# A change to a kernel

A Trainium2 kernel in Tile. Each change is traced through the code before it is run; then its result is given, and at the end why.

## The inputs

From the reference program:

~~~python
D_MODEL = 1024
BATCH = 1
SEQ = 256
DEPTH = 2
GRID_W = 64
CTX_LEN = 256
D_FF = ((8 * D_MODEL // 3 + 255) // 256) * 256
HALF_STEP = 0.5
N_MOD = 9
RMS_EPS = 1e-6
NEG_INF = -1e30
CONV_CH = D_MODEL // 4
CONV_K = 3
POOL_CH = D_MODEL // 4
POOL_WINDOWS = (2, 4, 8, 16)
POOL_GROUP = POOL_CH // 4
NA_HEAD_DIM = 64
NA_CH = D_MODEL // 2
NA_HEADS = NA_CH // NA_HEAD_DIM
NA_KH_MAX = 8
NA_KW = 16
NA_QC = 16
NA_KB = NA_QC + NA_KW - 1
D_MIX = CONV_CH + POOL_CH + NA_CH
OFF_B = CONV_CH
OFF_C = 2 * CONV_CH
OFF_P = 3 * CONV_CH
OFF_Q = 3 * CONV_CH + POOL_CH
OFF_K = OFF_Q + NA_CH
OFF_V = OFF_K + NA_CH
D_IN = OFF_V + NA_CH
DEPTH_2 = 1
D_MIX_2 = D_MODEL
RET_HEADS = 4
RET_DK = 128
RET_DV = 128
RET_CHUNK = 128
NSA_HEADS = 8
NSA_KV_GROUPS = 2
NSA_HPG = NSA_HEADS // NSA_KV_GROUPS
NSA_DH = 64
CMP_LEN = 32
CMP_STRIDE = 16
CMP_HID = 256
SEL_BLOCK = 64
SEL_TOPN = 16
WINDOW = 512
Q_BLOCK = 128
FORCED_SCORE = 1e9
ROPE_THETA = 10000.0
PEER_HEADS = 8
PEER_NKEYS = 128
def setup_inputs(seed=0):
    out = dict(first_inputs(seed))
    for name, value in second_inputs(seed + 1).items():
        if name != "x":
            out[name + "_2"] = value
    return out
def setup_inputs(seed=0):
    import zlib
    import numpy as np
    out = dict(_drawn_inputs(seed))
    spreads = {}
    factors = {'b_mod': 3.187,
     'norm_g': 4.059,
     'rpb': 8.0,
     'b_ada_2': 3.094,
     'g_norm_mix_2': 7.786,
     'pe_cmp_k_2': 8.0,
     'pe_cmp_v_2': 7.004,
     'w_cmp_k1_2': 3.443,
     'b_cmp_k1_2': 8.0,
     'w_cmp_k2_2': 3.182,
     'b_cmp_v1_2': 41.377,
     'g_norm_ffn_2': 6.626,
     'g_norm_final_2': 7.736}
    for name, (base, spread) in spreads.items():
        noise = np.random.default_rng([zlib.crc32(name.encode()), seed]).standard_normal(out[name].shape)
        drawn = base * np.exp(spread * noise) if base else spread * noise
        out[name] = __import__('jax').numpy.asarray(drawn.astype(out[name].dtype))
    for name, factor in factors.items():
        out[name] = (out[name] * factor).astype(out[name].dtype)
    return out
~~~

## The kernel

This version passes the check below. Parts that the changes do not touch are left out, as marked.

~~~python
from contextlib import ExitStack
import numpy as np
import concourse.bass as bass
import concourse.tile as tile
from concourse import mybir
F32 = mybir.dt.float32
F32R = mybir.dt.float32r
BF16 = mybir.dt.bfloat16
U32 = mybir.dt.uint32
AF = mybir.ActivationFunctionType
OP = mybir.AluOpType
AX = mybir.AxisListType
P = 128
S = 256
D = 1024
KD = D // P
# ... lines 17 to 26 left out
def shape_constants():
# ... lines 28 to 33 left out
    st = np.clip(qc - 8, 0, 48)
# ... lines 35 to 39 left out
    for g, w in enumerate((2, 4, 8, 16)):
# ... lines 41 to 84 left out
def lay_out(i):
# ... lines 86 to 94 left out
    def cols(v):
# ... lines 96 to 98 left out
    a["xin"] = ca(xx.reshape(2, S, KD, P).transpose(3, 0, 2, 1).reshape(P, 2 * KD * S))
    a["cv"] = np.stack([np.asarray(i["c"])[0], np.asarray(i["c_ctx"]), np.asarray(i["c_2"])[0]])
    a["cvt"] = ca(np.stack([np.asarray(i["c"])[0], np.asarray(i["c_ctx"])]).reshape(2, KD, P).transpose(2, 1, 0).reshape(P, 2 * KD))
    a["wmod0"] = ca(np.asarray(i["w_mod"])[0][:, :2 * D].reshape(KD, P, 2 * D))
    a["wmod"] = ca(np.asarray(i["w_mod"]).transpose(0, 2, 1).reshape(2, 72, P, D))
    a["wada"] = ca(np.asarray(i["w_ada_2"])[0].T.reshape(48, P, D))
    a["bmod"] = cols(i["b_mod"])
    a["bada"] = cols(np.asarray(i["b_ada_2"])[0])
    a["gn"] = np.concatenate([cols(i["norm_g"]), cols(i["final_g"]), cols(np.asarray(i["g_norm_mix_2"])[0]),
                              cols(np.asarray(i["g_norm_ffn_2"])[0])], 1)
    w1 = fm(np.asarray(i["ffn_w_in"]).reshape(4, D, 2 * DFF)).reshape(4, 2, NF, P, D)
    a["w1"] = ca(w1.transpose(0, 2, 1, 3, 4).reshape(4, 2 * NF, P, D))
    a["w2"] = fm(np.asarray(i["ffn_w_out"]).reshape(4, DFF, D))
# ... lines 112 to 123 left out
    a["pools"] = cols(i["pool_scale"])
# ... lines 125 to 132 left out
    a["win2t"] = ca(np.concatenate([vs, vw, gt], 1).reshape(KD, P, 280).transpose(1, 0, 2).reshape(P, KD * 280))
# ... lines 134 to 140 left out
    a["bc1"] = cols(np.stack([np.asarray(i["b_cmp_k1_2"])[0], np.asarray(i["b_cmp_v1_2"])[0]]))
# ... lines 142 to 145 left out
    a["wdn"] = ca(np.asarray(i["peer_down_2"])[0].reshape(P, P, KD, P).transpose(1, 3, 2, 0).reshape(P, P, D))
    a["wup"] = np.asarray(i["peer_up_2"])[0].reshape(P, P, D)
    a["gfin"] = np.asarray(i["g_norm_final_2"])[0] if np.asarray(i["g_norm_final_2"]).ndim > 1 else np.asarray(i["g_norm_final_2"])
    a["gfin"] = a["gfin"].reshape(1, D)
    a["con1"] = np.concatenate(list(CON1.values()), 1)
    a["conb"] = np.concatenate(list(CONB.values()), 1)
    a["con2"] = np.concatenate(list(CON2.values()), 1)
    return a
RG_YIELD = (1,)
MIX2_ORDER = [(s[0], int(s[1])) for s in "r0 q0 q1 c0 q2 c1 c2 q3 c3 c4 r1 c5 c6 c7 r2 r3".split()]
# ... lines 156 to 162 left out
class Stream:
    def __init__(self, nc, ahead, split_ahead):
        self.nc, self.units, self.pos, self.loaded, self.done = nc, [], 0, 0, 0
# ... lines 166 to 168 left out
        self.last = {}
        self.busy = 0
        self.held = False
    def add(self, label, ap, split=True):
        self.units.append((label, ap, ap.shape[-1], split))
    def ring(self, start, raw, hl):
        self.rings.append((start, raw, hl))
    def index(self, *label):
        return [u[0] for u in self.units].index(label)
    def free(self, which, u):
        return u < 0 or (u < self.done if which == 1 and self.units[u][3] else u < self.busy)
    def buf(self, i, which):
        r = [x for x in self.rings if x[0] <= i][-1][which]
        j = min(range(len(r)), key=lambda j: self.last.get((which, r[j][0]), -1))
        key = (which, r[j][0])
        if not self.free(which, self.last.get(key, -1)):
            return None
        self.last[key] = i
        return r[j][1]
    def load(self, upto):
        while self.loaded < min(upto, len(self.units)):
            i = self.loaded
            _, ap, n, _ = self.units[i]
            raw = self.buf(i, 1)
            if raw is None:
                return
            self.nc.sync.dma_start(raw[:, :n], ap)
            self.raws[i] = raw
            self.loaded += 1
    def split(self, upto):
        nc = self.nc
        while self.done < min(upto, len(self.units)):
            i = self.done
            self.load(i + 1)
            label, _, n, split = self.units[i]
            if i not in self.raws:
                return
            if split:
                hl = self.buf(i, 2)
                if hl is None:
                    return
                if hl.shape[-1] == SPLIT:
                    o = 8 if wide(label) else 0
                    hl = hl[:, o:o + 2048].rearrange("p (a n) -> p a n", a=2)
                raw = self.raws.pop(i)
                nc.scalar.activation(hl[:, 0, :n], raw[:, :n], AF.Copy)
                if i in (1, 2) or label[0] == "wdn" or (label[0] == "win2f" and label[1] > 7 or label[0] == "win2r" or label[:2] == ("winf", 1) and label[2] in (0, 4, 11) or label[0] == "wout2" and label[1] < 5):
                    nc.gpsimd.tensor_tensor(hl[:, 1, :n], raw[:, :n], hl[:, 0, :n].bitcast(F32), OP.subtract)
                else:
                    nc.vector.tensor_tensor(hl[:, 1, :n], raw[:, :n], hl[:, 0, :n].bitcast(F32), OP.subtract)
                self.hls[i] = hl
            self.done += 1
    def take(self, labels):
        self.busy = self.pos
        us = [self.next(*l, hold=True) for l in labels]
        return us
    def next(self, *label, hold=False):
        i = self.pos
        if not hold:
            self.busy = i
        assert self.units[i][0] == label, (self.units[i][0], label)
        self.pos += 1
        self.split(i + 1)
        assert self.done > i, (label, self.last, self.busy)
        if not self.held:
            self.split(i + 1 + self.split_ahead)
        self.load(i + 1 + self.ahead)
        if not self.units[i][3]:
            return self.raws.pop(i)
        return self.hls.pop(i)
def build(tc, I, out, dbg=None):
    with ExitStack() as ctx:
        Build(ctx, tc, I, out, dbg or {}).run()
class Build:
    def __init__(self, ctx, tc, I, out, dbg):
        self.ctx, self.tc, self.nc, self.I, self.out, self.dbg = ctx, tc, tc.nc, I, out, dbg
    def dump(self, name, ap):
        if name in self.dbg:
            self.nc.sync.dma_start(self.dbg[name], ap)
    def mm3(self, o, wh, wl, xh, xl, start, stop):
        mm = self.nc.tensor.matmul
# ... lines 250 to 266 stand in the diff
        return b
    def split2(self, dst, src):
        nc = self.nc
        nc.scalar.activation(dst[0], src, AF.Copy)
        nc.vector.tensor_tensor(dst[1], src, dst[0].bitcast(F32), OP.subtract)
    def run(self):
        nc, tc, ctx, I = self.nc, self.tc, self.ctx, self.I
        ctx.enter_context(tc.manual_schedule())
        base = ctx.enter_context(tc.tile_pool(name="base", bufs=1))
        psum = ctx.enter_context(tc.tile_pool(name="psum", bufs=1, space=bass.MemoryType.PSUM))
        self.bank = [psum.tile([P, 512], F32, name=f"bank{b}") for b in range(8)]
        self.X = base.tile([P, 2, KD, S], F32, name="X")
        self.Hh = base.tile([P, 2, KD, S], F32R, name="Hh")
        self.Hl = base.tile([P, 2, KD, S], F32R, name="Hl")
        raw = [base.tile([P, 1024], F32, name=f"raw{j}") for j in range(2)]
        base.tile([P, 56], F32, name="gap0")
        hl = [base.tile([P, SPLIT], F32R, name=f"hl{j}") for j in range(2)]
        self.con1 = base.tile([P, N1], F32, name="con1")
        self.mad2 = base.tile([P, 48], F32, name="mad2")
        self.half = base.tile([P, 4], F32, name="halfc")
        base.tile([P, 16], F32, name="gap1")
        self.sm = ctx.enter_context(tc.tile_pool(name="small", bufs=2))
        self.W = Stream(nc, 5, 3)
        self.plan()
        fb = ExitStack()
        fbp = fb.enter_context(tc.tile_pool(name="fb", bufs=1))
        self.G = fbp.tile([P, 2, 8, 512], F32R, name="G")
        self.Gh, self.Gl = self.G[:, 0], self.G[:, 1]
        self.raws = [("r0", raw[0]), ("r1", raw[1]), ("r2", fbp.tile([P, 1024], F32, name="raw2"))]
        fbp.tile([P, 56], F32, name="gap2")
        self.hls = [("h0", hl[0]), ("h1", hl[1])]
        self.hls += [(f"h{j}", fbp.tile([P, SPLIT], F32R, name=f"hl{j}")) for j in (2, 3)]
        W = self.W
        W.ring(0, self.raws, self.hls)
        cc = self.np_cc = base.tile([P, KD, 2], F32, name="cc")
        nc.sync.dma_start(cc.rearrange("p k c -> p (k c)"), I["cvt"])
        nc.sync.dma_start(self.con1, I["con1"])
        nc.vector.memset(self.half, -0.5)
        self.C = {k: self.con1[:, o:o + n] for k, (o, n) in OFF1.items()}
        self.ring = [0, 1, 2, 3, 4, 5]
        self.np = fb.enter_context(tc.tile_pool(name="norm", bufs=2))
        self.gn = self.np.tile([P, 72], F32, name="gn", bufs=1)
        nc.sync.dma_start(self.gn, I["gn"])
        with tc.tile_pool(name="mod", bufs=2) as mp:
            with tc.tile_pool(name="first", bufs=8) as self.fm:
                self.mods_setup(mp)
            self.first_block()
            self.need(2, 5)
        self.second_mix()
        self.peer(fb)
    def plan(self):
        I, W = self.I, self.W
        def ffn(l, w):
            n = 2 * l + w
            for fp, (f0, f1) in enumerate(FPARTS):
                for f in range(2 * f0, 2 * f1):
                    W.add(("w1", n, f), I["w1"][n, f])
                for d in range(8):
                    W.add(("w2", n, fp, d), I["w2"][n, d][:, f0 * P:f1 * P])
        for l in range(2):
            ffn(l, 0)
            for f in list(range(12, 16)):
                W.add(("winf", l, f), I["winf"][l, f])
            for k in range(4):
                W.add(("winv", l, k), I["winv"][l, k])
            for f in MIX_LINS[l]:
                W.add(("winf", l, f), I["winf"][l, f])
            for d in range(8):
                W.add(("wout", l, d), I["wout"][l, d])
            ffn(l, 1)
        w2t = I["win2t"].rearrange("p (k n) -> p k n", k=8)
        heads = lambda *fs: [W.add(("win2f", f), I["win2f"][f]) for f in fs]
        wide = lambda a, k: W.add(("win2r", a, k), I["win2r"][a, k])
        heads(4, 5, 6, 7)
        for k0, k1 in ((0, 3), (3, 6), (6, 8)):
            W.add(("win2t", k0), w2t[:, k0:k1].rearrange("p k n -> p (k n)"))
        for what, n in MIX2_ORDER:
            if what == "q":
                heads(n)
            elif what == "r":
# ... lines 347 to 362 left out
    def mods_setup(self, mp):
# ... lines 364 to 375 left out
        jobs = [(0, jt) for jt in range(72)] + [(1, jt) for jt in range(72)] + [(2, jt) for jt in range(48)]
        self.jobs, self.jload, self.jdone = jobs, 16, 16
        self.wm = {}
        self.rate, self.credit = 1.0, 0.0
    def first_mods(self):
        nc, I, W = self.nc, self.I, self.W
        cs = self.fm.tile([P, KD, 4], F32R, name="cs", bufs=1)
# ... lines 383 to 385 left out
        def x_in(a):
            nc.sync.dma_start(self.X[:, a].rearrange("p k t -> p (k t)"), I["xin"][:, a * KD * S:(a + 1) * KD * S])
# ... lines 388 to 390 left out
        for k in range(KD):
            w = self.fm.tile([P, 2 * D], F32, name=f"wn{k}", tag="w0", bufs=5)
            for h in range(1 if k < KD - 2 else 2):
                c = slice(0, 2 * D) if k < KD - 2 else slice(h * D, (h + 1) * D)
                nc.sync.dma_start(w[:, c], I["wmod0"][k][:, c])
            ws.append(w)
        W.load(3)
# ... lines 398 to 400 left out
        for d in range(KD):
            self.sq(d)
        self.stats(0)
        self.stats(1)
        for k in range(KD):
            for h in range(2):
                hl = parts[(2 * k + h) % 4]
                w = ws[k][:, h * D:(h + 1) * D]
                self.split2((hl[:, 0], hl[:, 1]), w)
                for n in range(2):
                    o = self.bank[2 * h + n][:4]
                    for a in range(2):
                        nc.tensor.matmul(o, cs[:, k], hl[:, a, n * 512:(n + 1) * 512], start=k + a == 0, stop=k == KD - 1 and a == 1)
            if k == 2:
                self.bcast(0)
                self.bcast(1)
        W.split(3)
        row = self.fm.tile([P, 2 * D], F32, name="row", tag="w0", bufs=5)[:4]
# ... lines 419 to 430 left out
        nc.vector.scalar_tensor_tensor(m[:, :, 8:], m[:, :, 8:], 1.0, self.gn[:, 0:8].unsqueeze(1).broadcast_to((P, 2, 8)),
                                       op0=OP.add, op1=OP.mult)
        W.load(6)
    def dot(self, l, jt, w):
        nc = self.nc
        junk = self.mp.tile([P, D], BF16, name=f"junk{l}_{jt}", tag="junk", bufs=1)
        if l == 2:
            outs = [(2, self.mad2[:, jt:jt + 1])]
        else:
            outs = [(c, self.mall[:, l, c, jt:jt + 1]) for c in ((0, 1) if l == 0 or jt < 40 else (0,))]
        for c, o in outs:
            nc.vector.scalar_tensor_tensor(junk, w, 1.0, self.cb[c], op0=OP.mult, op1=OP.mult, accum_out=o)
    def load_c(self, j, tag):
        nc = self.nc
        t = self.cb[j] = self.mp.tile([P, D], F32, name=f"cb{j}", tag=tag, bufs=1)
        nc.sync.dma_start(t, self.I["cv"][j:j + 1, :].broadcast_to((P, D)))
        return lambda: nc.scalar.activation(t, t, AF.Silu)
    def more(self, pool, end, n=2, stagger=False):
        W = self.W
        self.nmore = getattr(self, "nmore", 0) + 1
        new = [(f"m{self.nmore}_{j}", pool.tile([P, SPLIT], F32R, name=f"hm{self.nmore}_{j}", bufs=1)) for j in range(n)]
        e = W.index(*end)
        W.ring(W.done, self.raws, self.hls + new)
        if stagger:
            W.ring(e - 4, self.raws, self.hls)
            W.ring(e - 2, self.raws, new)
        W.ring(e, self.raws, self.hls)
    def tick(self):
        if self.jdone >= len(self.jobs):
            return
        self.credit += self.rate
        while self.credit >= 1.0:
            self.credit -= 1.0
            if self.jdone < len(self.jobs):
                self.job()
    def job(self):
        nc, mp, I = self.nc, self.mp, self.I
        while self.jload < min(self.jdone + 2, len(self.jobs)):
            l, jt = self.jobs[self.jload]
            t = mp.tile([P, D], F32, name=f"wm{l}_{jt}", tag="wm", bufs=2)
            nc.sync.dma_start(t, I["wada"][jt] if l == 2 else I["wmod"][l, jt])
            self.wm[self.jload] = t
            self.jload += 1
        while self.silu_c:
            self.silu_c.pop()()
        l, jt = self.jobs[self.jdone]
        w = self.wm.pop(self.jdone)
        self.jdone += 1
        if l == 2 and jt == 0:
            self.load_c(2, "cb1")()
        self.dot(l, jt, w)
        if jt % 8 == 7:
            self.finish_mod(l, jt // 8)
    def finish_mod(self, l, i):
        nc = self.nc
        if l < 2:
            for c in ((0, 1) if (l == 0 or i < 5) else (0,)):
                m = self.mall[:, l, c, i * 8:(i + 1) * 8]
                nc.vector.tensor_tensor(m, m, self.bmod[:, l, i * 8:(i + 1) * 8], OP.add)
                if i % 3 == 1:
                    g = self.gn[:, (l * 3 + i // 3) * 8:(l * 3 + i // 3 + 1) * 8]
                    nc.vector.scalar_tensor_tensor(m, m, 1.0, g, op0=OP.add, op1=OP.mult)
                if i in (2, 8):
                    nc.vector.tensor_scalar(m, m, 0.5, None, op0=OP.mult)
        else:
            m = self.mad2[:, i * 8:(i + 1) * 8]
            nc.vector.tensor_tensor(m, m, self.mada[:, i * 8:(i + 1) * 8], OP.add)
            if i in (1, 4):
                g = self.gn[:, 56:64] if i == 1 else self.gn[:, 64:72]
                nc.vector.scalar_tensor_tensor(m, m, 1.0, g, op0=OP.add, op1=OP.mult)
                if i == 1:
                    nc.vector.tensor_tensor(m, m, self.gn[:, 48:56], OP.mult)
    def need(self, l, i):
        last = (0, 72, 144)[l] + i * 8 + 8
        while self.jdone < last:
            self.job()
    def mod(self, l, c, i):
        self.need(l, i)
        if l == 2:
            return self.mad2[:, i * 8:(i + 1) * 8]
        return self.mall[:, l, c, i * 8:(i + 1) * 8]
    def norm(self, T, l, i):
        self.nT, self.nl, self.ni = T, l, i
        self.ndouble = l == 2 and i == 0
        self.nacc = self.np.tile([P, 512], F32, name="nacc", tag="nacc", bufs=1)
        self.nlast = self.np.tile([P, 512], F32, name="nlast", tag="nlast", bufs=1)
        self.nrow = {}
        self.nsq, self.nadd = [self.nlast], self.nc.gpsimd
# ... lines 519 to 528 stand in the diff
            if T == 512 and half is None:
                dst = dst.rearrange("p (a t) -> p a t", a=2)
            nc.scalar.activation(dst, x, AF.Square, scale=sc)
            if 0 < d < KD - 1:
                self.nadd.tensor_tensor(acc, last, acc, OP.add)
# ... lines 534 to 559 stand in the diff
        nc = self.nc
        nc.vector.tensor_scalar(ms, src, scale, EPS, op0=OP.mult, op1=OP.add)
        w = r.shape[-1]
        nc.gpsimd.tensor_tensor(r, ms, self.half[:, :w], OP.pow)
    def chunk(self, half, k):
        nc, T = self.nc, self.nT
        cond = half if T == 512 else 0
# ... lines 567 to 579 stand in the diff
        for k in range(k0, k1):
            nxt = self.chunk(half, k)
            if rest:
# ... lines 583 to 603 stand in the diff
                    if k == 5:
# ... lines 605 to 610 stand in the diff
        if step is None:
            self.tick()
        b = self.next_bank() if bank is None else bank
        for k in range(KD):
            xh, xl = self.h_(T, k)
            ks = slice(k * P, (k + 1) * P)
            self.mm3(self.bank_(b, T) if T == 256 else self.bank_(b, T).rearrange("p (a t) -> p a t", a=2),
                     u[:, 0, ks], u[:, 1, ks], xh, xl, k == 0, k == KD - 1)
            if step is not None:
                step(k)
        return b
    def tail(self, label, nk, T, gate, last=True, order=None, rest=None):
        nc = self.nc
        def evac(b, d, half):
            if half is None and T == 512:
                evac(b, d, 0)
# ... lines 627 to 633 stand in the diff
                if rest is not None and n < rest[1]:
                    next(rest[0], None)
                elif rest is not None:
                    for _ in rest[0]:
                        pass
                gh, gl = self.g_(T, k, half)
                for u, b in zip(us, bs):
# ... lines 641 to 647 stand in the diff
            if d0 >= nfull:
                break
            us = W.take([(*label, d) for d in range(d0, d1)])
            for d in late:
                self.sq(d)
            bs = [self.next_bank() for _ in us]
            run(us, bs, None, rest if d0 == 0 else None)
            if not last or d0 < 2:
                self.tick()
            for d, b in zip(range(d0, d1), bs):
# ... lines 658 to 672 stand in the diff
        W.load(W.pos + 6)
        self.sq(4)
        bs = [self.next_bank() for _ in us]
        for j, d in enumerate(range(5, 8)):
            run(us[j:j + 1], bs[j:j + 1], 0)
            evac(bs[j], d, 0)
            self.sq(d, 0)
        run(us[0:1], bs[0:1], 1)
        self.stats(0)
        run(us[1:2], bs[1:2], 1)
        evac(bs[0], 5, 1)
        self.sq(5, 1)
        self.bcast(0)
        self.chunks(0, 0, 4)
        run(us[2:3], bs[2:3], 1)
        evac(bs[1], 6, 1)
        self.sq(6, 1)
        evac(bs[2], 7, 1)
        self.sq(7, 1)
        self.chunks(0, 4, 6)
    def ffn(self, l, w, T, nxt, fp, early=False):
        nc = self.nc
        n = 2 * l + w
        i = 2 * w
        def glu(f, ba, bb):
            s = fp.tile([P, 512], F32, name="silu", tag="silu")[:, :T]
            nc.scalar.activation(s, self.bank_(ba, T), AF.Silu)
            nc.vector.tensor_tensor(s, s, self.bank_(bb, T), OP.mult)
            self.split2(self.g_(T, f), s)
        for fpi, (f0, f1) in enumerate(FPARTS):
            f = f0
            if fpi == 0:
                bs = self.group([("w1", n, j) for j in range(3)], T, early)
                glu(0, bs[0], bs[1])
                glu(1, bs[2], self.lin(("w1", n, 3), T))
                f = 2
            while f < f1:
                ba = self.lin(("w1", n, 2 * f), T)
                bb = self.lin(("w1", n, 2 * f + 1), T)
                glu(f - f0, ba, bb)
                f += 1
            last = fpi == 2
            if last:
                self.norm(T, *nxt)
            self.tail(("w2", n, fpi), f1 - f0, T, lambda c: self.mod(l, c, 3 * i + 2), last)
    def first_block(self):
        nc = self.nc
        self.chunks(0, 0, KD)
        X2 = self.X.rearrange("p a k t -> p (a k t)")
        mods = lambda l, i: lambda c: self.mod(l, c, i)
        with self.tc.tile_pool(name="f0", bufs=2) as fp:
            self.more(fp, ("winf", 0, 12), stagger=True)
            self.ffn(0, 0, 512, (0, 1), fp, early=True)
        self.dump("x_f0", X2)
        self.mixer(0, 512)
        with self.tc.tile_pool(name="f1", bufs=2) as fp:
            self.more(fp, ("winf", 1, 12), stagger=True)
            self.norm(512, 0, 2)
            self.tail(("wout", 0), 8, 512, mods(0, 5), order=MIX_ORDER[0])
            self.dump("x_m0", X2)
            self.ffn(0, 1, 512, (1, 0), fp)
            self.dump("x_l0", X2)
            self.ffn(1, 0, 512, (1, 1), fp)
        self.mixer(1, 256)
        with self.tc.tile_pool(name="f2", bufs=2) as fp:
            self.more(fp, ("win2f", 4))
            self.norm(256, 1, 2)
            self.tail(("wout", 1), 8, 256, mods(1, 5), order=MIX_ORDER[1])
            self.dump("x_m1", X2)
            self.ffn(1, 1, 256, (2, 0), fp)
    def mixer(self, l, T):
        nc, tc, I = self.nc, self.tc, self.I
        nseg = T // S
        ntt = T // P
        MH, ML = self.Gh, self.Gl
        with tc.tile_pool(name=f"mix{l}", bufs=2) as p:
            K = p.tile([P, 4, 512], F32, name="K", bufs=1)
            V = p.tile([P, 4, 512], F32, name="V", bufs=1)
            Q = p.tile([P, 4, T], F32, name="Q", bufs=1)
            conb = p.tile([P, NB], F32, name="conb", bufs=1)
# ... lines 753 to 764 left out
            bs.append(self.lin(("winf", l, 15), 512))
            for j, b in enumerate(bs):
                nc.scalar.activation(K[:, j], self.bank[b], AF.Copy)
            bs = [self.next_bank() for _ in range(4)]
            for kp in range(4):
                u = self.W.next("winv", l, kp)
                for k2 in range(2):
                    k = 2 * kp + k2
                    ks = slice(k2 * 512, (k2 + 1) * 512)
                    for t in range(4):
                        c = slice((t % 2) * P, (t % 2 + 1) * P)
                        hh, hl = self.Hh[:, t // 2, k, c], self.Hl[:, t // 2, k, c]
# ... lines 777 to 779 left out
                        nc.tensor.matmul(o, hl, u[:, 0, ks], start=False, stop=k == KD - 1)
            for t, b in enumerate(bs):
# ... lines 782 to 786 left out
            for j in range(4):
                for kind in ("x", "c") if T == 512 else ("x",):
                    for qt in range(2):
                        for h in (2 * j, 2 * j + 1):
                            items.append((kind, h, qt))
# ... lines 792 to 802 left out
            def pool_sums(pc, b):
# ... lines 804 to 812 left out
                hi = slice(64, P)
                lo = slice(0, 64)
                add(sa[:, :, 1:L], vp[:, :, 0:L - 1], vp[:, :, 1:L])
                q4 = hi if pc == 0 else slice(0, P)
# ... lines 817 to 824 left out
            def pool(pc):
                ic = C["icnt"][:, pc * S:(pc + 1) * S].unsqueeze(1).broadcast_to((P, nseg, S))
                def mean(sl, n):
                    sr, m = sums[pc][n], sums[pc][2]
                    nc.vector.tensor_tensor(m[sl, :, 8:S + 8], sr[sl, :, 8:S + 8], ic[sl], OP.mult)
# ... lines 830 to 832 left out
                todo.extend([lambda: mean(slice(0, 64), 1), lambda: mean(slice(64, P), 2), rest,
# ... lines 834 to 859 left out
            def gate(ci, t, bb):
                todo.extend([lambda: nc.vector.tensor_tensor(t["out"], t["out"], v3(self.bank_(bb, T)), OP.mult),
                             lambda: self.split2([v3(a) for a in self.g_(T, ci)], t["out"])])
            def lin(f, b):
                return self.lin(("winf", l, f), T, step, b)
            if T == 512:
# ... lines 866 to 870 left out
                gate(0, t, lin(2, 0))
# ... lines 872 to 874 left out
                todo.append(lambda: pool_in(1, b))
# ... lines 876 to 880 left out
                gate(1, t, bb)
            else:
# ... lines 883 to 887 left out
                todo.append(lambda: pool_in(1, b))
# ... lines 889 to 893 left out
                gate(0, t, lin(2, (0, 0)))
                bh = lin(1, (2, 0))
                t = conv(1, bh, lin(5, (2, 1)))
                gate(1, t, lin(3, (1, 0)))
# ... lines 898 to 901 left out
    def attention(self, l, p, C, Q, K, V, bias, items, T):
# ... lines 903 to 923 left out
        def score(i):
            for i in (i, i + 1):
                kind, h, qt = items[i]
                L = 512 if kind == "x" else 256
                pr = slice((h % 2) * 64, (h % 2) * 64 + 64)
# ... lines 929 to 932 left out
        def soft(i):
# ... lines 934 to 942 left out
            else:
                nc.vector.tensor_reduce(st[:, 0:1], o, axis=AX.X, op=OP.max)
# ... lines 945 to 962 left out
        def pv(i):
# ... lines 964 to 973 left out
            if i % 4 == 2:
                src = ot_b[:, q4 * 256:(q4 + 1) * 256]
                gh, gl = self.Gh[:, 4 + h // 2], self.Gl[:, 4 + h // 2]
                c0 = 256 if kind == "c" else 0
                self.split2((gh[:, c0:c0 + 256], gl[:, c0:c0 + 256]), src)
# ... lines 979 to 1002 left out
    def second_mix(self):
        nc, tc, I, W = self.nc, self.tc, self.I, self.W
        T = S
        with tc.tile_pool(name="mix2", bufs=1) as p:
            Xc = self.X[:, 1].rearrange("p k t -> p (k t)")
# ... lines 1008 to 1010 left out
            Xf = self.X.rearrange("p a k t -> p a (k t)")
            Hf = [H[:, 1].rearrange("p k t -> p (k t)").rearrange("p (a n) -> p a n", a=2) for H in (self.Hh, self.Hl)]
# ... lines 1013 to 1034 left out
            def rope(b, dst, kind, scale=1.0, out=None):
                src = p.tile([P, T], F32, name="rsrc", tag="rsrc", bufs=3)
                nc.scalar.activation(src, self.bank[b][:, :T], AF.Copy, scale=scale)
                def rest():
                    o = self.bank[self.next_bank()][:, :T] if out is None else out
# ... lines 1040 to 1044 left out
                late.append(rest)
# ... lines 1046 to 1054 left out
            def tokens(u, k, c0, n, o):
                for t in range(2):
                    hh, hl = [H[:, 0, k, t * P:(t + 1) * P] for H in (self.Hh, self.Hl)]
                    nc.tensor.matmul(o[t], hh, u[:, 0, c0:c0 + n], start=k == 0, stop=False)
                    nc.tensor.matmul(o[t], hh, u[:, 1, c0:c0 + n], start=False, stop=False)
                    nc.tensor.matmul(o[t], hl, u[:, 0, c0:c0 + n], start=False, stop=k == KD - 1)
# ... lines 1061 to 1066 left out
            IM = []
# ... lines 1068 to 1070 left out
            def blocks(kv):
                Y = p.tile([P, 2, T], F32, name=f"Y{kv}")
# ... lines 1073 to 1076 left out
                IM.append((p.tile([P, 16, 2, 15], F32, name=f"IM{kv}"), Y))
# ... lines 1078 to 1101 left out
            def second(kv, hid):
                o = ho[kv][:, 320:384]
                for g in range(2):
                    gs = slice(g * 64, (g + 1) * 64)
# ... lines 1106 to 1118 left out
            def hidden(kv):
                hs = p.tile([P, T], F32, name="rsrc", tag="rsrc", bufs=3)
                nc.scalar.activation(hs[:60], ho[kv][:60, :256], AF.Copy)
                def rest():
                    o = ho[kv][:, 256:320].rearrange("p (c n) -> p c n", c=2)
                    for hc in range(2):
                        nc.tensor.matmul(o[:, hc, :30], hs[:60, hc * P:(hc + 1) * P], twice[:60], start=True, stop=True)
# ... lines 1126 to 1129 left out
                    late.append(lambda: second(kv, hid[kv]))
                late.append(rest)
            for kv in range(2):
                hid.append(p.tile([P, 2, 2, 1 + 3 * kv, 16], F32, name=f"hid{kv}"))
# ... lines 1134 to 1181 left out
            for n, f in enumerate((8, 12, 9, 13, 10, 14, 11, 15)):
                u = W.next("win2f", f)
                o = self.bank[n % 2][:, :T]
                for k in range(KD):
                    xh, xl = self.h_(T, k)
                    ks = slice(k * P, (k + 1) * P)
                    self.mm3(o, u[:, 0, ks], u[:, 1, ks], xh, xl, k == 0, k == KD - 1)
# ... lines 1189 to 1204 left out
            self.tail(("wout2",), 8, T, lambda c: self.mod(2, 0, 2), order=(0, 1, 4, 5, 6, 2, 3, 7), rest=(rest(), 5))
# ... lines 1206 to 1208 left out
            self.dump("x_s", self.X[:, 0].rearrange("p k t -> p (k t)"))
            self.ring = [0, 1, 2, 3, 4, 5]
            self.pq = self.group([("wpq", f) for f in range(4)], T)
    def nsa(self, p, C, NQ, KS, VT, GT, KC, VC):
# ... lines 1213 to 1217 left out
        for qt in range(2):
            scb = [sc_b[g][:, :64].rearrange("p (h n) -> p h n", h=4) for g in range(2)]
            for g in range(2):
                for j in range(4):
                    gs = slice(g * 64, (g + 1) * 64)
# ... lines 1223 to 1231 left out
            nc.vector.tensor_reduce(st[:, 0], ev, axis=AX.X, op=OP.max)
# ... lines 1233 to 1235 left out
            nc.vector.tensor_reduce(st[:, 1], ev, axis=AX.X, op=OP.add)
# ... lines 1237 to 1240 left out
            ces.append(e)
# ... lines 1242 to 1246 left out
        def score(i):
# ... lines 1248 to 1251 left out
            for b in range(2):
                for g in range(2):
                    gs = slice(g * 64, (g + 1) * 64)
# ... lines 1255 to 1327 left out
    def retention(self, p, C, RQ, RK, RV, RG):
# ... lines 1329 to 1341 left out
        def value(h):
            o, s = out(h), ss.pop(h)
            hs = slice(h * P, (h + 1) * P)
            nc.tensor.matmul(o[:, :P], s[:, :P], RV[:, 0, hs], start=True, stop=True)
            nc.tensor.matmul(o[:, P:S], s[:, P:S], RV[:, 0, hs], start=True, stop=False)
            nc.tensor.matmul(o[:, P:S], s[:, S:], RV[:, 1, hs], start=False, stop=True)
# ... lines 1348 to 1374 left out
        for st in stages:
            if st is None:
# ... lines 1377 to 1380 left out
    def peer(self, fb):
        nc, tc, I, W = self.nc, self.tc, self.I, self.W
        T = S
        ident = self.C["ident"]
        xd = tc.dram_tile([P, 2 * D], F32, name="xd")
        Xf = self.X.rearrange("p a k t -> p a (k t)")
# ... lines 1387 to 1396 left out
        def expert(e, between=None):
# ... lines 1398 to 1400 left out
            for k in range(KD):
                xh, xl = self.h_(T, k)
                ks = slice(k * P, (k + 1) * P)
                self.mm3(o, u[:, 0, ks], u[:, 1, ks], xh, xl, k == 0, k == KD - 1)
                if between is not None and k % 2:
# ... lines 1406 to 1416 left out
        with tc.tile_pool(name="topk", bufs=1) as p:
            xt = p.tile([P, 2, D], F32, name="xt", tag="cand0")
            for t in range(2):
                for d0 in (0, 4):
                    b = 6 + d0 // 4
                    for d in range(4):
                        nc.tensor.transpose(self.bank[b][:, d * P:(d + 1) * P], self.X[:, 0, d0 + d, t * P:(t + 1) * P], ident)
# ... lines 1424 to 1439 left out
            for f in range(16):
                if f + 4 < 16:
                    bs.append(self.lin(("wpq", f + 4), T))
# ... lines 1443 to 1448 left out
            while spare is not None and e < NSA - 4:
# ... lines 1450 to 1452 left out
                while spare is not None and spare > 0:
                    c = next(top, None)
                    spare = None if c is None else spare - c
# ... lines 1456 to 1494 left out
        def place(g, e):
            bv = self.bank[wb[g % 3]].rearrange("p (t e) -> p e t", e=P)
            ts = slice(4 * g, 4 * g + 4)
# ... lines 1498 to 1540 left out
    def topk(self, p, iota, SC, SEL):
# ... lines 1542 to 1583 left out
        for a in range(2):
            for t in range(2):
# ... lines 1586 to 1593 left out
                nc.vector.tensor_reduce(SEL[:, a, t], flat, axis=AX.X, op=OP.add)
# ... lines 1595 to 1598 left out
        for t in range(2):
            nc.vector.tensor_reduce(ss[t][:, 0], w[t], axis=AX.X, op=OP.add)
# ... lines 1601 to 1605 left out
    def finish(self, slots, xd, pp):
        nc, I, W = self.nc, self.I, self.W
        acc = [[self.bank[4 + 2 * t + c] for c in range(2)] for t in range(2)]
        cs = {}
        Hx = self.Hh[:, 0].rearrange("p k t -> p (k t)")
# ... lines 1611 to 1620 left out
        def ends():
            nc.sync.dma_start(SA[:, :2048], xd)
            nc.sync.dma_start(gf, I["gfin"].broadcast_to((P, D)))
# ... lines 1624 to 1629 left out
        def up(e, u, t, c, outer=False):
            ts = slice(t * P, (t + 1) * P)
# ... lines 1632 to 1651 left out
        for t in range(2):
# ... lines 1653 to 1655 left out
            for n in range(2):
                c = slice(n * 512, (n + 1) * 512)
                nc.vector.tensor_tensor(tmp[:, c], acc[t][n], gab[:, c], OP.mult)
                nc.vector.tensor_tensor(xt[:, t, c], xt[:, t, c], tmp[:, c], OP.add)
                nc.scalar.activation(tmp[:, c], xt[:, t, c], AF.Square, scale=D ** -0.5, accum_out=st[:, n:n + 1])
# ... lines 1661 to 1663 left out
            for n in range(2):
                c = slice(n * 512, (n + 1) * 512)
# ... lines 1666 to 1670 left out
def kernel(**inputs):
# ... lines 1672 to 1677 left out
    out = nc.dram_tensor("out_0_dram", (S, D), F32, kind="ExternalOutput").ap()
# ... lines 1679 to 1681 left out
    return r.results[0]["out_0_dram"].reshape(1, S, D)
~~~

## The check

Each version is built for the chip and then run in the instruction-level simulator with its race detector on. The run must end, and the outputs must be finite and agree with the reference within bounds. A version can fail by a data race, a semaphore race, a deadlock, NaN or inf, wrong values, a read of memory that it has not written, or a refusal by the build. The simulator fills memory that was never written with NaN and refuses most reads of bytes that still belong to an earlier tile. Tile gives a tile its slot at its first write; tiles of one tag take their slots in the order in which the code first writes them, while other ready work may be reordered; a deadlock over slots is found when the kernel is built.

## Change 1, to the kernel above

~~~diff
--- before.py
+++ after.py
@@ -250,17 +250,21 @@
         mm(o, wh, xh, start=start, stop=False)
         mm(o, wh, xl, start=False, stop=False)
         mm(o, wl, xh, start=False, stop=stop)
+    def part(self, A, T, k, half):
+        if T == 512:
+            return A[:, :, k, :] if half is None else A[:, half, k, :]
+        return A[:, 0, k, :] if half is None else A[:, 0, k, half * P:(half + 1) * P]
     def x_(self, T, d, half=None):
-        return self.X[:, :, d, :] if T == 512 and half is None else self.X[:, half or 0, d, :]
+        return self.part(self.X, T, d, half)
     def h_(self, T, k, half=None):
-        return [H[:, :, k, :] if T == 512 and half is None else H[:, half or 0, k, :] for H in (self.Hh, self.Hl)]
+        return [self.part(H, T, k, half) for H in (self.Hh, self.Hl)]
     def g_(self, T, k, half=None):
-        c = slice(0, T) if half is None else slice(half * S, half * S + S)
+        c = slice(0, T) if half is None else slice(half * T // 2, (half + 1) * T // 2)
         return [G[:, k, c] for G in (self.Gh, self.Gl)]
     def bank_(self, b, T, half=None):
         if isinstance(b, tuple):
-            b, half = b
-        return self.bank[b][:, :T] if half is None else self.bank[b][:, half * S:half * S + S]
+            return self.bank[b[0]][:, b[1] * S:b[1] * S + S]
+        return self.bank[b][:, :T] if half is None else self.bank[b][:, half * T // 2:(half + 1) * T // 2]
     def next_bank(self):
         b = self.ring[0]
         self.ring = self.ring[1:] + self.ring[:1]
@@ -519,10 +523,10 @@
     def sq(self, d, half=None):
         nc, T = self.nc, self.nT
         x = self.x_(T, d, half)
-        sl = slice(0, T) if half is None else slice(half * S, half * S + S)
+        sl = slice(0, T) if half is None else slice(half * T // 2, (half + 1) * T // 2)
         jobs = [(sl, 1.0)]
         if self.ndouble:
-            jobs.append((slice(S, 2 * S), self.gn[:, 48 + d:49 + d]))
+            jobs.append((slice(S + sl.start, S + sl.stop), self.gn[:, 48 + d:49 + d]))
         for sl, sc in jobs:
             acc, last = self.nacc[:, sl], (self.nlast if d == KD - 1 else self.nsq[d % len(self.nsq)])[:, sl]
             dst = acc if d == 0 else last
@@ -534,26 +538,31 @@
     def stats(self, half):
         nc = self.nc
         st = self.bank[6][:, half * 8:half * 8 + 4]
-        nset = 4 if self.ndouble else 2
-        for j in range(nset):
-            c0 = half * S + j * P
+        hs = self.nT // 2
+        n = hs // P
+        cols = [half * hs + j * P for j in range(n)]
+        if self.ndouble:
+            cols += [S + c for c in cols]
+        for j, c0 in enumerate(cols):
             nc.tensor.matmul(st[:, j:j + 1], self.nacc[:, c0:c0 + P], self.C["ones"][:, 0:1], start=True, stop=False)
             nc.tensor.matmul(st[:, j:j + 1], self.nlast[:, c0:c0 + P], self.C["ones"][:, 0:1], start=False, stop=True)
         ms = self.sm.tile([P, 8], F32, name="ms", tag="ms")
         r = self.sm.tile([P, 8], F32, name="rstd", tag="rstd")
-        self.rpow(r[:, 0:2], ms[:, 0:2], st[:, 0:2], 1.0 / D)
-        order = [0, 1]
+        self.rpow(r[:, 0:n], ms[:, 0:n], st[:, 0:n], 1.0 / D)
+        order = list(range(n))
         if self.ndouble:
-            nc.vector.tensor_tensor(ms[:, 2:4], r[:, 0:2], r[:, 0:2], OP.mult)
-            nc.vector.tensor_tensor(ms[:, 4:6], ms[:, 2:4], st[:, 2:4], OP.mult)
-            self.rpow(r[:, 2:4], ms[:, 6:8], ms[:, 4:6], 1.0 / D)
-            nc.vector.tensor_tensor(r[:, 2:4], r[:, 2:4], r[:, 0:2], OP.mult)
-            order = [2, 3, 0, 1]
+            nc.vector.tensor_tensor(ms[:, 2:3], r[:, 0:1], r[:, 0:1], OP.mult)
+            nc.vector.tensor_tensor(ms[:, 4:5], ms[:, 2:3], st[:, 1:2], OP.mult)
+            self.rpow(r[:, 2:3], ms[:, 6:7], ms[:, 4:5], 1.0 / D)
+            nc.vector.tensor_tensor(r[:, 2:3], r[:, 2:3], r[:, 0:1], OP.mult)
+            order = [2, 0]
         R = self.bank[7]
-        self.nrow[half] = R[:, half * S:half * S + S], [r[:, o:o + 1] for o in order]
+        self.nrow[half] = R[:, half * hs:(half + 1) * hs], [r[:, o:o + 1] for o in order]
     def bcast(self, half):
         R, cols = self.nrow[half]
-        rows = [R[:, :P], R[:, P:]] + ([self.bank[7][:, S + j * P:S + (j + 1) * P] for j in range(2)] if self.ndouble else [])
+        rows = [R[:, j * P:(j + 1) * P] for j in range(self.nT // S)]
+        if self.ndouble:
+            rows.append(self.bank[7][:, S + half * P:S + (half + 1) * P])
         for o, c in zip(rows, cols):
             self.nc.tensor.matmul(o, c.broadcast_to((P, P)), self.C["ident"], start=True, stop=True)
     def rpow(self, r, ms, src, scale):
@@ -567,13 +576,11 @@
         s1 = self.mod(self.nl, cond, 3 * self.ni + 1)[:, k:k + 1]
         s0 = self.mod(self.nl, cond, 3 * self.ni)[:, k:k + 1]
         R = self.nrow[half][0]
-        t = self.np.tile([P, S], F32, name="ht", tag="ht", bufs=3)
+        t = self.np.tile([P, S], F32, name="ht", tag="ht", bufs=3)[:, :T // 2]
         x = self.x_(T, k, half)
         nc.vector.scalar_tensor_tensor(t, x, s1, R, op0=OP.mult, op1=OP.mult)
         hh, hl = self.h_(T, k, half)
         nc.scalar.activation(hh, t, AF.Identity, bias=s0)
-        if self.ndouble:
-            nc.vector.scalar_tensor_tensor(x, x, self.gn[:, 48 + k:49 + k], self.bank[7][:, S:], op0=OP.mult, op1=OP.mult)
         return lambda: nc.vector.scalar_tensor_tensor(hl, t, s0, hh.bitcast(F32), op0=OP.add, op1=OP.subtract)
     def chunks(self, half, k0, k1):
         rest = None
@@ -583,21 +590,25 @@
                 rest()
             rest = nxt
         rest()
+    def rescale(self):
+        for k in range(KD):
+            x = self.x_(self.nT, k)
+            self.nc.vector.scalar_tensor_tensor(x, x, self.gn[:, 48 + k:49 + k], self.bank[7][:, S:], op0=OP.mult, op1=OP.mult)
     def group(self, labels, T, early=False):
         W = self.W
         W.held = True
         us = W.take(labels)
         W.held = False
         bs = [self.next_bank() for _ in us]
-        for half in range(T // S):
-            if half == T // S - 1:
+        for half in range(2):
+            if half == 1:
                 W.split(W.pos + W.split_ahead)
             for k in range(KD):
                 xh, xl = self.h_(T, k, half)
                 for u, b in zip(us, bs):
                     ks = slice(k * P, (k + 1) * P)
                     self.mm3(self.bank_(b, T, half), u[:, 0, ks], u[:, 1, ks], xh, xl, k == 0, k == KD - 1)
-                if T == 512 and half == 0:
+                if half == 0:
                     if k == 2 and not early:
                         self.stats(1)
                         self.chunks(0, 6, KD)
@@ -605,6 +616,8 @@
                         if not early:
                             self.bcast(1)
                         self.chunks(1, 0, KD)
+        if self.ndouble:
+            self.rescale()
         return bs
     def lin(self, label, T, step=None, bank=None):
         u = self.W.next(*label)
@@ -627,7 +640,7 @@
                 evac(b, d, 1)
                 return
             x = self.x_(T, d, half)
-            g = gate(half or 0)
+            g = gate(half or 0 if T == 512 else 0)
             nc.vector.scalar_tensor_tensor(x, self.bank_(b, T, half), g[:, d:d + 1], x, op0=OP.mult, op1=OP.add)
         def run(us, bs, half, rest=None):
             for n, k in enumerate(order or range(nk)):
@@ -641,7 +654,7 @@
                     ks = slice(k * P, (k + 1) * P)
                     self.mm3(self.bank_(b, T, half), u[:, 0, ks], u[:, 1, ks], gh, gl, n == 0, n == nk - 1)
         W = self.W
-        nfull = 5 if last and T == 512 else 8
+        nfull = 5 if last else 8
         late = ()
         first = 3 if order and T == S else 2
         for d0, d1 in ((0, first), *((d, d + 1) for d in range(first, 8))):
@@ -658,15 +671,6 @@
                 evac(b, d, None)
             late = range(d0, d1) if last else ()
         if not last:
-            return
-        if T == 256:
-            W.busy = W.pos
-            W.split(W.pos + 4)
-            W.load(W.pos + 6)
-            self.sq(7)
-            self.stats(0)
-            self.bcast(0)
-            self.chunks(0, 0, KD)
             return
         us = W.take([(*label, d) for d in range(5, 8)])
         W.split(W.pos + 3)
~~~

### Trace

1. The hunks in order.
 - `part`, `x_`, `h_`: at T=256 a half is now 128 columns of segment 0 in X, Hh and Hl.
 - `g_`, `bank_`: a half is T/2 columns; a tuple bank keeps S-wide halves.
 - `sq`: T/2 slices; the `ndouble` slice is offset by S in `nacc`/`nlast`.
 - `stats`, `bcast`: n = T/2/128 columns in bank 6; rows in bank 7; tags `ms`, `rstd`.
 - `chunk`: `ht` is sliced; the in-place rescale of X is removed.
 - `rescale`: new, reads bank 7 `[:, S:]`, writes X.
 - `group`: always two halves; calls `rescale` when `ndouble`.
 - `tail`: `gate` index, `nfull` 5 for every last tail, the T=256 ending removed.

2. Indexing at T=512. `part` gives `A[:, :, k, :]` for None and `A[:, half, k, :]` otherwise, as before. In `g_`, `half * T // 2` is 0 or 256 and the end is 256 or 512. `stats(1)`: hs=256, n=2, cols 256 and 384, as before. `bcast`: `self.nT // S` = 2 rows. The 512 path computes the same values.

3. Indexing at T=256. `part` with half 1 gives `A[:, 0, k, 128:256]`. Bank half 1 is columns 128:256 and g half 1 is 128:256. Every operand in `mm3` is then 128 wide. `ht` is `[:, :128]`, matching R `[:, half*128:(half+1)*128]`. X[:, 1] is never touched, so the reuse of that half as scratch (`Xc = self.X[:, 1]...`) is not met.
 The gate: `half or 0 if T == 512 else 0` parses as `(half or 0) if T == 512 else 0`. At T=256 it is 0, so conditioning row 1 is never asked for.

4. Does the last tail at T=256 square every d once? With `first`=2 the passes are (0,2), (2,3), (3,4), (4,5), then a break at d0=5. `late` runs `sq` on 0,1, then 2, then 3; after the loop `sq(4)`. With `first`=3: (0,3), (3,4), (4,5), again leaving 4. Then d=5,6,7 go half 0 with `sq(d, 0)`, and later 5,6,7 half 1 with `sq(d, 1)`. Each element of X is evacuated before its square. `nacc` starts at d=0 whole width. Closed by those lines.

5. Does `stats(0)` read only finished columns? At T=256 it reads `nacc` and `nlast` columns 0:128, plus 256:384 if `ndouble`. `sq(5,1)` afterwards writes 128:256 and `slice(S + sl.start, S + sl.stop)` = 384:512. These are disjoint. `stats(1)` is in `group` at k==2 and reads 128:256 and 384:512 after `sq(7, 1)`.

6. The `ndouble` algebra. For half 0, cols = [0, 256]: st[:,0] is the plain sum and st[:,1] the g-weighted sum. r0 = rstd; ms2 = r0²; ms4 = ms2·st1; r2 = pow(...)·r0. `order = [2, 0]` matches the old [2,3,0,1]. `rows` are bank 7 `[0:128]` and `[256:384]`; half 1 gives `[128:256]` and `[384:512]`. `tensor_tensor(ms[:, 4:5], ms[:, 2:3], st[:, 1:2])` has one PSUM input, which the Trainium skill's PSUM page allows. `pow` on GpSimd takes `ms` and `half`, both SBUF.

7. Does the rescale come too early or miss columns? `chunk` for both halves reads the unscaled x. `rescale` runs after the half loop, when `bcast(0)` from the tail and `bcast(1)` at k==5 have filled 256:512 of bank 7. Each of eight calls has X[:, 0, k, :] 256 wide and bank `[:, S:]` 256 wide. Nothing in `group` reads X after that. `ndouble` is reset by the next `norm`, so `wpq`'s group does not rescale. A second group call under norm (2,0) would rescale twice; it would also have repeated `chunks` for a 512 norm, and `second_mix` prints no such call.

8. Are chunks 6,7 of half 0 and all of half 1 made for every T=256 norm? Norm (1,2): the `wout` 1 tail is followed by `ffn(1, 1, 256, ...)`, whose first act is `group`. Norm (2,1): the `wout2` tail is followed by `self.group([("wpq", f) ...], T)`. If it were `lin`, H would be stale. The printed lines do not settle it; a four-unit run before the `win2t` units fits a group call, and `rope` takes a bank number and evacuates that bank itself.

9. In `group` at half 0, k=0..2 read H half 0 chunks 0..2, made in the tail along with 3, 4, 5. At k==2 chunks 6,7 are issued, before k=6 reads them. At k==5 half 1 is made, before the second loop. So no unwritten column is read.

10. PSUM accumulation. In one bank, half 0's accumulation stops before half 1's first matmul with `start`. The Trainium skill's PSUM page says such a matmul clears bits, not data, so columns 0:128 keep their sums. Each unit has its own bank. Stats in bank 6 run each pair start/stop in turn. DVE reads of bank 7 against `bcast(1)` writes are ordered by Tile's same-bank tracking.

11. Weight buffers. In `f2`, `more` gives a ring of 6 until `win2f` 4, then 4. `take` of 5..7 sets `busy = pos`, freeing all earlier units: 3 of 6 needed. `W.split(W.pos + 3)` stops by returning None when a buffer is held. Next, the `win2f` units from 4 on: `take` sets `busy` past 5..7, so the buffers of 5..7 are free and the assert holds. Both hm tiles are last read inside `f2`. For `wout2` the ring is left out, but the first take of that tail is already three units.

12. Does `wout2`'s tail hold banks 6 or 7 when `stats(0)` and `bcast(0)` write them? Formerly all evacuations came first; now three banks are still open. `self.ring = [0, 1, 2, 3, 4, 5]` is set after the tail, so the ring during it is unseen. If it gave bank 6 or 7 to d=5..7, `stats(0)` would clear an open group. `rest` itself is drained in the first pass by `for _ in rest[0]`, before any stats. No printed line puts 6 or 7 there.

13. Slots and scopes. `ms`/`rstd` need at most two live tiles, one per half, with bufs=2. `ht` has 3 for one pending `rest()`. `self.np` and `gn` live in `fb`, which is handed to `peer` only after `second_mix`. `need(2, 5)` finishes the modulation before the pool `mod` closes, so later `mod(2, ...)` calls start no job.

14. Weighing: every printed path is consistent in shape, order and coverage. The riskiest new access is the late read of bank 7 by `rescale`, closed by `bcast(1)` in `group` ahead of it. Two places remain open, the first call of `second_mix` and the bank ring under `wout2`; either would give wrong values. The forecast is a pass.

Verdict before the run: it passes the check (chance of passing: 77 in 100).

### Result

The version passed the check. It also gave the right result on a Trainium2 chip.

## Why change 1 passed

A near version read memory that it had not written, or went out of bounds:

~~~text
RuntimeError: Attempt to read data for sbuf tensor mall_110 (id: 22) accessed memory that's uninitialized
~~~

From that version to this one:

~~~diff
--- before.py
+++ after.py
@@ -641,5 +641,5 @@
                 return
             x = self.x_(T, d, half)
-            g = gate(half or 0)
+            g = gate(half or 0 if T == 512 else 0)
             nc.vector.scalar_tensor_tensor(x, self.bank_(b, T, half), g[:, d:d + 1], x, op0=OP.mult, op1=OP.add)
         def run(us, bs, half, rest=None):
~~~

The change makes `half` mean two things. At T=512 it picks a segment, and so a conditioning row; at T=256 it picks 128 columns of segment 0. With `nfull = 5 if last else 8`, the tail at T=256 now reaches `evac(bs[0], 5, 1)`, so half 1 is passed to the gate there for the first time.

`g = gate(half or 0 if T == 512 else 0)` parses as `(half or 0) if T == 512 else 0`, so at T=256 the gate always takes row 0. The near version had `gate(half or 0)`. In layer 1 the `wout` tail's gate is `self.mod(1, 1, 5)` for half 1, which returns `self.mall[:, 1, 1, 40:48]`. `dot` fills row 1 only for `l == 0 or jt < 40`, and `finish_mod` only for `i < 5`, so those columns have no writer. The message, "sbuf tensor mall_110 ... uninitialized", names that tensor; the `wout` 1 tail is its likely first reader. In `chunk`, `cond = half if T == 512 else 0` already guards the other use.

In the kernel before the change, `nfull` was 8 at T=256, so `evac` ran only with `half` None and took row 0. The rule comes from the code, and the message confirms it.

The trace in hindsight. The forecast was right. Step 3 decided it: it parsed the gate expression and found row 0 at T=256, but it did not name the unwritten `mall` columns 40:48 that row 1 would reach. Step 14 ranked the bank 7 read by `rescale` as riskiest, while the near version failed at the gate.

Step 13 holds in "`need(2, 5)` finishes the modulation before the pool `mod` closes, so later `mod(2, ...)` calls start no job": 144 + 40 + 8 = 192 = 72 + 72 + 48.

Step 12 is false in "`stats(0)` would clear an open group". `run(us[0:1], bs[0:1], 1)` has reached its stop before `stats(0)`, and half 1 of the other two banks has not begun, so no group in `bs` is open there. `stats(0)` writes only the first columns of bank 6, in the half already evacuated. Step 14 repeats the error where it says that the ring would give wrong values.

Steps 8 and 12 rested on left-out lines: the first call of `second_mix` and the ring under `wout2`. The pass settles both for the simulator, and the right result on the chip agrees.

To carry over. When a change gives an index such as `half` a second meaning for one shape, check every table it also selects, here the gate's conditioning row, and whether that row is ever written for the layer.
